# Two-layer trunk with chunked recurrent mixing, causal attention and wide MLP

A Trainium2 kernel in raw Bass, and a series of changes to it. Each change is traced through the code, then its result is given.

Each of two layers runs a mixer over eight column pairs and then an MLP, with every engine executing its own program and ordering itself by counted semaphores. The sync engine streams weight slots into a ring of four `raw` buffers, the Scalar engine makes the high half of each slot, the Vector engine and GpSimd make the low half, and the Tensor engine multiplies them in ticks of a quarter slot. Inside `mixer` the Tensor engine interleaves these ticks, through `fill`, with the small products of the recurrence in the banks `mb[0]` to `mb[3]`. Six levels build a triangular inverse in `mb[0]` and `mb[1]` from X, which the Vector engine reads out of `mb[2]` and `mb[3]`. A loop over four chunks of 64 tokens then carries the state `St`, after which the attention of the same pair is computed.

## The inputs

The reference program's inputs, by name, type and shape:

~~~text
x: float32 [1, 256, 2048]
norm_mix_pre: float32 [2, 2048]
norm_mix_post: float32 [2, 2048]
norm_mlp_pre: float32 [2, 2048]
norm_mlp_post: float32 [2, 2048]
w_in: float32 [2, 2048, 6400]
w_in_vres: float32 [1, 2048, 32]
shift_mu: float32 [2, 3328]
shift_mu_vres: float32 [1, 32]
decay_w0: float32 [2, 1024]
decay_w2: float32 [2, 64, 1024]
iclr_a0: float32 [2, 1024]
iclr_a2: float32 [2, 64, 1024]
vres_v0: float32 [1, 1024]
vres_v2: float32 [1, 32, 1024]
gate_g2: float32 [2, 128, 1024]
k_k: float32 [2, 1024]
k_a: float32 [2, 1024]
r_k: float32 [2, 16, 64]
lnx_gain: float32 [2, 1024]
lnx_bias: float32 [2, 1024]
w_out: float32 [2, 2048, 2048]
w_up: float32 [2, 2048, 8192]
w_down: float32 [2, 8192, 2048]
~~~

## The kernel

This version passes the check below. Parts that the changes do not touch are left out, as marked.

~~~python
from contextlib import ExitStack
import numpy as np
import concourse.bass as bass
from concourse import mybir
F32 = mybir.dt.float32
F32R = mybir.dt.float32r
I8 = mybir.dt.uint8
ALU = mybir.AluOpType
ACT = mybir.ActivationFunctionType
AX = mybir.AxisListType
P = 128
SEQ = 256
D = 2048
DEPTH = 2
KT = D // P
C = 1024
HEAD = 64
PAIRS = C // P
N_SHIFT = 3 * C + 256
N_IN = N_SHIFT + 3 * C
FF = 4 * D
CHUNK = 64
NCH = SEQ // CHUNK
VRES = 32
DECAY_C = 0.5 * float(np.exp(-0.5))
SHIFT = DECAY_C * CHUNK
EPS = 1e-6
LNX_EPS = 64e-5
SCALE = P ** -0.5
LEVELS = 6
ROUND = 4
SK = 4
LEAD = 3
NB = D // 512
OUT_SLOTS = ([(0, 0, 1), (0, 2, 3), (0, 8, 9), (0, 10, 11), (0, 4, 5), (0, 12, 13), (0, 6, 14), (1, 0, 1), (0, 15, 7)]
             + [(1, kt, kt + 1) for kt in range(2, KT, 2)]
             + [(nb, kt, kt + 1) for nb in (2, 3) for kt in range(0, KT, 2)])
OUT_END = (8, 15, 23, 31)
# ... lines 39 to 41 left out
NCONST = C_SCAN + NCH * (CHUNK + 1)
NFIRST = C_GRAM
# ... lines 44 to 70 left out
def trunk(nc, consts, levels, x, norm_mix_pre, norm_mix_post, norm_mlp_pre, norm_mlp_post, w_in, w_in_vres,
          shift_mu, shift_mu_vres, decay_w0, decay_w2, iclr_a0, iclr_a2, vres_v0, vres_v2,
          gate_g2, k_k, k_a, r_k, lnx_gain, lnx_bias, w_out, w_up, w_down, out):
    with ExitStack() as ctx:
        def sb(name, shape, dt=F32):
            return ctx.enter_context(nc.sbuf_tensor("b_" + name, shape, dt))
        def sem(name):
            return ctx.enter_context(nc.semaphore(name))
        bank = [ctx.enter_context(nc.psum_tensor(f"gemm_bank{i}", [P, 512], F32)) for i in range(4)]
        mb = [ctx.enter_context(nc.psum_tensor(f"mix_bank{i}", [P, 512], F32)) for i in range(4)]
# ... lines 81 to 108 left out
        AR = sb("AR", [P, 2, 2, P])
# ... lines 110 to 112 left out
        AKV = sb("AKV", [P, 2, P])
        Rb = sb("Rb", [P, 2, P])
        U = sb("U", [P, 2, P])
# ... lines 116 to 128 left out
        G = yof[:, 0:2048].rearrange("p (n g t) -> p n g t", n=4, g=4)
        TT = yof[:, 2048:2304].rearrange("p (n t) -> p n t", n=4)
        YT = yof[:, 2304:2560].rearrange("p (n t) -> p n t", n=4)
        X = yof[:, 2560:2816].rearrange("p (n t) -> p n t", n=4)
# ... lines 133 to 170 left out
        names = ["lw_in", "pair_done", "diffed", "shifted", "v_kept", "kk_sq", "lora_w", "lora_a", "lora_g", "lora_v",
# ... lines 172 to 174 left out
                 "bonus_sum", "bonus_ready", "turned", "tm_ready", "gram_sum", "gram_ready",
                 "n_sum", "x_ready", "yt_ready", "lev_sum", "tt_ready", "akv_sum", "akv_out", "r_sum", "r_out",
                 "u_sum", "u_out", "s_sum", "s_tmp", "s_out", "y_sum", "y_mean", "y_cen", "y_sq", "y_var", "y_root",
                 "y_rinv", "y_norm", "y_turned", "y_gain", "y_bonus", "y_scaled", "y_gated", "y_hi", "x_free",
# ... lines 179 to 188 left out
        N_SLOTS = k
        def runs(l):
            return [(0, 1, "first"), (1, 2, ""), (3, 1, "last")]
        def turn_bank(m, p):
            free = bank[0:2] if m == 0 else bank[2:4]
            return (mb + free + mb[0:2])[p]
        def turned_tile(m, kt):
            return turn_bank(m, kt // 2)[:, SEQ * (kt % 2):SEQ * (kt % 2) + SEQ]
        def block_cols(nb):
            return slice(512 * nb, 512 * nb + 512)
        def wait_alone(eng, semaphore, value):
            if not isinstance(value, int):
                value = eng.snap(eng.to_reg(value))
            eng.wait_ge(const_in, 32)
            eng.wait_ge(semaphore, value)
        def blocks(ap, lv, odd):
            dims = "p a" if len(ap.shape) == 3 else "p"
            ap = ap.rearrange(f"{dims} (n h b) -> {dims} n h b", h=2, b=1 << lv)
            return ap[:, :, :, odd, :] if dims == "p a" else ap[:, :, odd, :]
        def y_cols(w, u):
            at = CHUNK * u
            return mb[2 + w][:, at:at + CHUNK]
        def loop(eng, n, body):
            if n == 1:
                body(0)
            else:
                with eng.Fori(0, n) as i:
                    body(i)
        block = ctx.enter_context(nc.Block())
        @block.sync
        def _(sp):
            def fetch(k, d, parts):
                r = k % ROUND
                if not (isinstance(d, int) and k + 4 * d < ROUND):
                    sp.wait_ge(hi_done, k + 4 * d - ROUND + 1)
                    sp.wait_ge(lo_done, k + 4 * d - ROUND + 1)
                for a, b, src in parts:
                    sp.dma_start(raw[r][:, :, a:b], src).then_inc(landed[r], 32 // len(parts))
            def fetch_rows(k, d, parts):
                r = k % ROUND
                sp.wait_ge(hi_done, k + 4 * d - ROUND + 1)
                sp.wait_ge(lo_done, k + 4 * d - ROUND + 1)
                wide = raw[r][:, :, :].rearrange("p a b -> p (a b)").rearrange("p (k n) -> p k n", n=512)
                for a, b, src in parts:
                    sp.dma_start(wide[:, a:b, :], src).then_inc(landed[r], 32 // len(parts))
            def view(w):
                return w.rearrange("(kt p) n -> p kt n", p=P)
            def pair_group(l, k, d, i, g):
                w = view(w_in[l])
                a, b = ((0, C), (2 * C, N_SHIFT), (N_SHIFT + C, N_SHIFT + 2 * C))[g]
                for j in range(4):
                    kts = slice(SK * j, SK * j + SK)
                    fetch(k + j, d, [(0, P, w[:, kts, bass.ds(a + i * P, P)]),
                                     (P, 2 * P, w[:, kts, bass.ds(b + i * P, P)])])
            sp.dma_start(cst[:, 0:NFIRST], consts[:, 0:NFIRST]).then_inc(first_in, 16)
            for j, g in enumerate((norm_mix_pre, norm_mix_post, norm_mlp_pre, norm_mlp_post)):
                sp.dma_start(tm[32 * j:32 * j + 32, 0, 2, :],
                             g.rearrange("l (a b) -> (l a) b", b=P)).then_inc(gain_in, 16)
            for nb in range(NB):
                sp.dma_start(xt[:, :, block_cols(nb)],
                             x[0].rearrange("(u p) f -> p u f", p=P)[:, :, block_cols(nb)]).then_inc(x_in[nb], 16)
            def late_constants():
                sp.dma_start(cst[:, NFIRST:], consts[:, NFIRST:]).then_inc(const_in, 16)
                sp.dma_start(qr[:, :, :].rearrange("p a b -> p (a b)")[:, 0:CHUNK * LEVELS],
                             levels).then_inc(const_in, 16)
            for l in range(DEPTH):
# ... lines 255 to 271 left out
                def turn(i):
                    pair_group(l, k + 8, i * 3, i, 2)
                    for g in range(2):
                        pair_group(l, k + 12 + 4 * g, i * 3, i + 1, g)
# ... lines 276 to 289 left out
                        def up_turn(i):
                            for j in range(8):
                                fetch(k + j, qq * 16 + i * 2,
                                      [(0, 256, up[:, SK * (j % 4):SK * (j % 4) + SK,
                                                   bass.ds(qq * D + i * 512 + 256 * (j // 4), 256)])])
                        loop(sp, 4, up_turn)
                        def down_turn(i):
                            for j in range(8):
                                fetch_rows(k + 32 + j, qq * 16 + i * 2,
                                           [(0, 2, down[:, bass.ds(qq * KT + 2 * j, 2), bass.ds(i * 512, 512)])])
# ... lines 300 to 308 left out
        def _(pool):
# ... lines 310 to 316 left out
            for l in range(DEPTH):
# ... lines 318 to 322 left out
                for at, src, n in rows:
                    pool.dma_start(stage[at:at + n, l, :], src.rearrange("(a b) -> a b", b=P)).then_inc(prm_in, 16)
                if l:
                    pool.dma_start(stage[MU_V:MU_V + 1, l, 0:VRES],
                                   shift_mu_vres[l - 1:l, :]).then_inc(prm_in, 16)
            def pair_weights(l, i):
                cols = bass.ds(i * P, P)
                pool.dma_start(lw[0:64, 0, :], decay_w2[l][:, cols]).then_inc(e["lw_in"], 16)
                pool.dma_start(lw[64:128, 0, :], iclr_a2[l][:, cols]).then_inc(e["lw_in"], 16)
                pool.dma_start(lw[:, 1, :], gate_g2[l][:, cols]).then_inc(e["lw_in"], 16)
                if l:
                    pool.dma_start(lw[0:VRES, 2, :], vres_v2[l - 1][:, cols]).then_inc(e["lw_in"], 16)
            pair_weights(0, 0)
            def unit(l, i, n, tiles, slot, after):
                pool.wait_ge(tile_out, tiles - 2)
                pool.wait_ge(e["x_free"], n + 1)
# ... lines 339 to 341 left out
                for j in range(2):
# ... lines 343 to 345 left out
                    nc.gpsimd.tensor_tensor(wlo[at][:, :], raw[at][:, :, :].rearrange("p a b -> p (a b)"),
                                            whi[at][:, :].bitcast(F32), ALU.subtract).then_inc(lo_done, 1)
                pool.wait_ge(e["pair_done"], n + 1)
                pool.wait_ge(tile_out, tiles)
# ... lines 350 to 367 left out
            def fetch_gain_row(m, gain):
                for nb in range(NB):
                    pool.dma_start(gain_row[nb], gain[block_cols(nb)].unsqueeze(0).to_broadcast([P, 512]))\
                        .then_inc(gain_row_in, 16)
# ... lines 372 to 384 left out
        def _(pe):
# ... lines 386 to 401 left out
            def group(k, d, tiles, act, b0, after={}):
                if not (isinstance(tiles, int) and tiles <= 0):
                    pe.wait_ge(tile_out, tiles)
                for kt in range(KT):
                    tick(k + kt // SK, d, kt % SK, act, kt, b0, kt == 0, kt == KT - 1)
                    if kt in after:
                        after[kt]()
# ... lines 409 to 439 left out
            def first_group(m, k, b0):
                for p in range(6 if m else 8):
                    turn_pair(m, p)
                for kt in range(KT):
                    pe.wait_ge(h_lo, KT * m + kt + 1)
                    tick(k + kt // SK, 0, kt % SK, hT, kt, b0, kt == 0, kt == KT - 1)
                    if m and kt in (2, 4):
                        turn_pair(m, 6 + kt // 4)
            def spread(m):
                pe.wait_ge(x_diag, m + 1)
                mm(mb[0][:, 0:P], ones, sh[:, 0, 0:P], start=True, stop=True)
                mm(mb[0][:, P:2 * P], ones, sh[:, 0, P:2 * P], start=True, stop=True).then_inc(x_spread, 1)
            def pair_ticks(a, b, k, d, tiles):
                for x in range(a, b):
                    g, kt = x // KT, x % KT
                    if kt == 0:
                        pe.wait_ge(tile_out, tiles + 2 * (g == 2))
                    tick(k + x // SK, d, x % SK, hT, kt, (2, 0, 2)[g], kt == 0, kt == KT - 1)
# ... lines 458 to 466 left out
            pe.wait_ge(first_in, 16)
            stage = tm[:, :, :, :].rearrange("p a b c -> p (a b) c")
            pe.wait_ge(gain_in, 64)
            turned(mb[1][:, 0:P], stage[:, 2, :], ident).then_inc(gain_turned, 1)
            def key_norms(n):
                pe.wait_ge(e["kk_sq"], n + 1)
                mm(mb[0][:, SEQ:2 * SEQ], blk, rn[:, :], start=True, stop=True).then_inc(e["n2_sum"], 1)
            def mixer(l, i, n, tiles, fill, more=True):
                V = n + 1
# ... lines 476 to 484 left out
                if l:
                    mm(mb[3][:, 0:SEQ], lw[0:VRES, 2, :], lact[0:VRES, 2, :], start=True,
                       stop=True).then_inc(e["lora_v"], 1)
                fill(7)
                pe.wait_ge(e["t1_ready"], V)
                if l:
                    pe.wait_ge(e["v_tanh"], V - PAIRS)
                mm(mb[3][:, SEQ:2 * SEQ], blk, t1[:, :], start=True, stop=True).then_inc(e["bonus_sum"], 1)
                fill(4)
                pe.wait_ge(e["w_tanh"], V)
                pe.wait_ge(e["a_tanh"], V)
# ... lines 496 to 498 left out
                for u in range(2):
                    for a, src in enumerate((btl[:, u, :], ktl[:, u, :], sh[:, 2, P * u:P * u + P])):
                        m = turned(mb[u][:, P * a:P * a + P], src, ident)
                    m.then_inc(e["turned"], 1)
                fill(3)
                for u in range(2):
                    pe.wait_ge(e["bonus_ready"] if u else e["g_out"], V)
                    pe.wait_ge(e["tm_ready"], 2 * n + u + 1)
                    for src, cols in ((ktl, slice(0, 256)), (btl, slice(256, 512))):
                        for h in range(2):
                            hs = slice(HEAD * h, HEAD * h + HEAD)
                            ar = AR[hs, u, :, :].rearrange("p a b -> p (a b)")
                            m = mm(mb[(2 * h + u + 2) % 4][:, cols], src[hs, u, :], ar, start=True, stop=True)
                            if src is btl:
                                m.then_inc(e["gram_sum"], 1)
                    fill(3 if u else 2)
                pe.wait_ge(e["gram_ready"], 4 * n + 4)
                for unit in range(4):
                    h, u = unit // 2, unit % 2
                    at = P * u + HEAD * h
                    m = mm(mb[1][:, at:at + HEAD], G[:, unit, 0, :], tm[:, u, 2, HEAD * h:HEAD * h + HEAD],
                           start=True, stop=True)
                m.then_inc(e["akv_sum"], 1)
                halves = (slice(0, CHUNK), slice(CHUNK, P))
                for u in range(2):
                    for j in range(2):
                        for h in range(2):
                            hs = slice(HEAD * h, HEAD * h + HEAD)
                            m = mm(y_cols(h, u)[halves[j ^ h], :], AR[hs, u, 0, halves[j ^ h]],
                                   btl[hs, u, halves[j ^ h]], start=u == 0, stop=False, skip_group_check=True)
                m.then_inc(e["n_sum"], 1)
                for w in range(2):
                    if w:
                        wait_alone(pe, e["akv_out"], V)
                    for u in range(2):
                        for half in halves:
                            mm(mb[w][half, CHUNK * u:CHUNK * u + CHUNK], ident[half, half], G[half, 2 * w + u, 2, half],
                               start=u == 0, stop=False, skip_group_check=True)
                for lv in range(LEVELS):
                    for w in range(2):
                        wait_alone(pe, e["x_ready"], 2 * LEVELS * n + 2 * lv + w + 1)
                        if lv:
                            wait_alone(pe, e["yt_ready"], 2 * (LEVELS - 1) * n + 2 * lv + w - 1)
                        for u in range(2):
                            unit = 2 * w + u
                            old = (lambda half: YT[half, unit, :]) if lv else (lambda half: G[half, unit, 2, half])
                            if lv < LEVELS - 1:
                                for half in halves:
                                    mm(blocks(y_cols(w, u)[half, :], lv, 0), old(half),
                                       blocks(X[half, unit, :], lv, 0), start=False, stop=False, skip_group_check=True)
                            for half in halves:
                                m = mm(mb[w][half, CHUNK * u:CHUNK * u + CHUNK], X[half, unit, :], old(half),
                                       start=False, stop=lv == LEVELS - 1, skip_group_check=True)
                        m.then_inc(e["lev_sum"], 1)
                wait_alone(pe, e["tt_ready"], 2 * n + 2)
                for c in range(NCH):
                    u, rows = c // 2, slice(CHUNK * (c % 2), CHUNK * (c % 2) + CHUNK)
                    if c:
                        pe.wait_ge(e["s_out"], (NCH - 1) * n + c)
                        mm(mb[0][rows, 0:P], AR[:, u, 0, rows], St[:, c, :], start=True,
                           stop=True).then_inc(e["r_sum"], 1)
                        fill(1)
                        wait_alone(pe, e["r_out"], (NCH - 1) * n + c)
                    rhs = Rb if c else AKV
                    for h in range(2):
                        hs = slice(HEAD * h, HEAD * h + HEAD)
                        m = mm(mb[0][rows, P + HEAD * h:P + HEAD * h + HEAD], TT[rows, 2 * h + u, :],
                               rhs[rows, u, hs], start=True, stop=True)
                    m.then_inc(e["u_sum"], 1)
                    m = mm(mb[3][rows, P * u:P * u + P], AR[:, u, 1, rows], St[:, c, :], start=True, stop=False,
                           skip_group_check=True)
                    if c == 0:
                        m.then_inc(e["x_free"], 1)
                    if c < NCH - 1:
                        mm(mb[2][:, 0:P], tm[rows, u, 1, :], tm[rows, u, 2, :], start=True, stop=False)
                    fill(1 if c else 2)
                    pe.wait_ge(e["u_out"], NCH * n + c + 1)
                    if c < NCH - 1:
                        mm(mb[2][:, 0:P], tm[rows, u, 0, :], U[rows, u, :], start=False,
                           stop=True).then_inc(e["s_sum"], 1)
                    if c % 2:
                        for h in range(2):
                            hs = slice(HEAD * h, HEAD * h + HEAD)
                            at = P * u + HEAD * h
                            mm(mb[3][:, at:at + HEAD], G[:, 2 * h + u, 1, :], tm[:, u, 2, hs], start=False,
                               stop=False, skip_group_check=True)
                            m = mm(mb[3][:, at:at + HEAD], G[:, 2 * h + u, 3, :], U[:, u, hs], start=False,
                                   stop=True, skip_group_check=True)
                        m.then_inc(e["y_sum"], 1)
                    if 0 < c < NCH - 1:
                        fill(1)
                fill(3)
                pe.wait_ge(e["roped"], V)
                mm(mb[1][:, 0:P], qr[:, 0, 0:P], qr[:, 1, 0:P], start=True, stop=True)
                mm(mb[1][:, P:3 * P], qr[:, 0, P:2 * P], qr[:, 1, :], start=True,
                   stop=True).then_inc(e["score_sum"], 1)
                fill(2)
                pe.wait_ge(e["masked"], V)
                for u in range(2):
                    m = turned(mb[1][:, P * u:P * u + P], zt[:, 5, 1 + P * u:1 + P * u + P], ident)
                m.then_inc(e["va_turned"], 1)
                if more:
                    key_norms(n + 1)
                fill(3)
                pe.wait_ge(e["probs"], V)
                for j in range(3):
                    m = turned(mb[2][:, P * j:P * j + P], sm[:, P * j:P * j + P], ident)
                m.then_inc(e["p_turned"], 1)
                fill(2)
                pe.wait_ge(e["va_out"], V)
                pe.wait_ge(e["p_out"], V)
                mm(mb[1][:, 0:2 * P], vt[:, 0, :], pt[:, 0:2 * P], start=True, stop=False)
                mm(mb[1][:, P:2 * P], vt[:, 1, :], pt[:, 2 * P:3 * P], start=False, stop=True).then_inc(e["o_sum"], 1)
                fill(2)
                if more:
                    pe.wait_ge(e["n2_root"], V + 1)
                pe.wait_ge(e["y_norm"], V)
                for u in range(2):
                    m = turned(mb[0][:, P * u:P * u + P], yn[:, u, :], ident)
                m.then_inc(e["y_turned"], 1)
                fill(48)
            for l in range(DEPTH):
                k, t = start[l, "lora"]
                first_group(2 * l, k, 2 * (1 - l))
                if l == 0:
                    pe.wait_ge(prm_in, 16 * (8 + 8 + 2))
                    for j in range(2):
                        m = turned(mb[2][:, P * j:P * j + P], stage[:, j, :], ident)
                    m.then_inc(prm_turned, 1)
# ... lines 628 to 644 left out
                def filler(ticks, end):
                    at = [0]
                    def fill(m):
                        ticks(at[0], min(end, at[0] + m))
                        at[0] = min(end, at[0] + m)
                    return fill
                if l:
                    pe.wait_ge(e["pair_done"], PAIRS + 1)
                key_norms(PAIRS * l)
                loop(pe, PAIRS - 1, lambda i: mixer(l, i, PAIRS * l + i, t + 4 + i * 6, filler(
                    lambda a, b: pair_ticks(a, b, k + 8, i * 3, t + 4 + i * 6), 48)))
# ... lines 656 to 673 left out
                Y = 40 * l + 8
# ... lines 675 to 677 left out
                        def up_turn(i):
                            for g in range(2):
                                pe.wait_ge(y_out, Y + qq * 8 - 2 * (1 - g))
                                group(k + 4 * g, qq * 16 + i * 2, t + 2 * g - 2 + qq * 16 + i * 4, hT, 2 * g)
# ... lines 682 to 700 left out
        def _(act):
# ... lines 702 to 710 left out
            def halves(k, d, tiles, b0, n=2):
                act.wait_ge(slot_used, k + 4 * d + 1)
                if not (isinstance(tiles, int) and tiles <= 0):
                    act.wait_ge(tile_out, tiles)
                for b in range(n):
                    f(xl[:, b, :], bank[b0 + b][:, SEQ:2 * SEQ], ACT.Copy).then_inc(half_out, 1)
            def group(k, d, tiles, b0, skip=0):
                for j in range(skip, 4):
                    hi(k + LEAD + j, d)
                halves(k + 3, d, tiles, b0)
# ... lines 721 to 728 left out
            def y_square(m, nb, u, src):
                f(junk(hT, nb, u), src, ACT.Square, accum_out=nrm[:, 4 * u + nb:4 * u + nb + 1]).then_inc(sq_y, 1)
            def x_norm(m, gain, k):
                def tiles(a, b):
                    for kt in range(a, b):
                        act.wait_ge(h_turned, 8 * m + kt // 2 + 1)
                        f(hT[:, kt, 0, :], turned_tile(m, kt), ACT.Copy, scale=gain(kt)).then_inc(h_hi, 1)
                def root():
                    act.wait_ge(tot_x, m + 1)
                    f(nrm[:, 22:24], nrm[:, 20:22], ACT.Sqrt, bias=col_eps, scale=1.0 / D).then_inc(root_x, 1)
# ... lines 739 to 764 left out
            def y_root(m):
                act.wait_ge(tot_y, m + 1)
                f(nrm[:, 18:20], nrm[:, 16:18], ACT.Sqrt, bias=col_eps, scale=1.0 / D).then_inc(root_y, 1)
            def gain(l, which):
                return lambda j: prm[:, 2, 32 * which + 16 * l + j:32 * which + 16 * l + j + 1]
            def key_norms(n):
                act.wait_ge(e["n2_sum"], n + 1)
                f(rn[:, :], mb[0][:, SEQ:2 * SEQ], ACT.Sqrt).then_inc(e["n2_root"], 1)
            def mixer(l, i, n, tiles, step, finish, more=True):
                V = n + 1
                half = lambda c: drv[:, l, bass.ds(c + i, 1)]
                step(-1)
                finish(-1)
                act.wait_ge(e["lora_w"], V)
                f(eN[:, :, :].rearrange("p a b -> p (a b)"), mb[0][:, 0:SEQ], ACT.Tanh, bias=half(HALF),
# ... lines 780 to 784 left out
                    f(xs[:, 0, :], mb[3][:, 0:SEQ], ACT.Tanh, bias=half(HALF + 16), scale=0.5).then_inc(e["v_tanh"], 1)
                act.wait_ge(e["cum_ready"], V)
                f(eP[:, :, :], cs[:, :, :], ACT.Exp, bias=col_shift).then_inc(e["e_pos"], 1)
                f(eN[:, :, :], cs[:, :, 1:], ACT.Exp, bias=col_nshift, scale=-1.0).then_inc(e["e_neg"], 1)
                f(eC[:, :], cs[:, :, CHUNK], ACT.Exp).then_inc(e["e_chunk"], 1)
                step(0)
                act.wait_ge(e["lora_g"], V)
                f(gs[:, :], mb[2][:, 0:SEQ], ACT.Copy).then_inc(e["g_out"], 1)
                step(1)
                for u in range(2):
                    act.wait_ge(e["turned"], 2 * n + u + 1)
                    f(tm[:, u, :, :].rearrange("p a b -> p (a b)"), mb[u][:, 0:384], ACT.Copy)\
                        .then_inc(e["tm_ready"], 1)
                step(2)
                step(3)
                finish(0)
                act.wait_ge(e["akv_sum"], V)
                f(AKV[:, :, :].rearrange("p a b -> p (a b)"), mb[1][:, 0:256], ACT.Copy).then_inc(e["akv_out"], 1)
                for lv in range(1, LEVELS):
                    for w in range(2):
                        act.wait_ge(e["lev_sum"], 2 * LEVELS * n + 2 * lv - 1 + w)
                        f(YT[:, 2 * w:2 * w + 2, :], mb[w][:, 0:P].rearrange("p (a b) -> p a b", a=2),
                          ACT.Copy).then_inc(e["yt_ready"], 1)
                for c in range(NCH):
                    u, rows = c // 2, slice(CHUNK * (c % 2), CHUNK * (c % 2) + CHUNK)
                    act.wait_ge(e["u_sum"], NCH * n + c + 1)
                    f(U[rows, u, :], mb[0][rows, P:2 * P], ACT.Copy).then_inc(e["u_out"], 1)
                    if c == 0:
                        act.wait_ge(tile_out, tiles + 2)
                        for a, b in ((0, 64), (64, 0)):
                            f(xs[a:a + 64, :, :], zt[b:b + 64, 3:5, 1:SEQ + 1], ACT.Copy).then_inc(e["swapped"], 1)
                    if c == 1:
                        step(4)
                    if c == 2:
                        step(5)
                    if c == 3:
                        step(6)
                        finish(1)
                        step(7)
                        act.wait_ge(e["nmax"], V)
                        for a, (x0, x1) in enumerate(((0, P), (P, 3 * P))):
# ... lines 826 to 834 left out
                act.wait_ge(e["y_var"], V)
                f(small[:, 4:8], small[:, 4:8], ACT.Sqrt, bias=col_lnx, scale=1.0 / HEAD).then_inc(e["y_root"], 1)
                if more:
                    key_norms(n + 1)
                def attention_hi():
                    act.wait_ge(e["o_sum"], V)
                    f(mT[:, bass.ds(PAIRS + i, 1), 0, :], mb[1][:, 0:256].unsqueeze(1),
                      ACT.Copy).then_inc(e["o_hi"], 1)
                if not more:
                    attention_hi()
                step(8)
                step(9)
                if more:
                    attention_hi()
                step(10)
                act.wait_ge(e["y_gated"], V)
                f(mT[:, bass.ds(i, 1), 0, :], yf[:, :].unsqueeze(1), ACT.Copy).then_inc(e["y_hi"], 1)
# ... lines 852 to 854 left out
            for l in range(DEPTH):
# ... lines 856 to 870 left out
                def turn(i):
                    def finish(g):
                        halves(k + 11 + 4 * g, i * 3, t + 4 + 2 * g + i * 6, (2, 2, 0)[g + 1])
                    mixer(l, i, PAIRS * l + i, t + 4 + i * 6, lambda j: hi(k + 8 + j + LEAD, i * 3), finish)
                key_norms(PAIRS * l)
                loop(act, PAIRS - 1, turn)
                def finish(g):
                    if g < 1:
                        halves(k + 95 + 4 * g, 0, t + 46 + 2 * g, 2)
# ... lines 880 to 891 left out
                for q0, nq, kind in runs(l):
                    def quarter(q):
                        qq = q + q0
                        def up_turn(i, skip=0):
                            for g in range(2):
                                T = t + 2 * g + qq * 16 + i * 4
# ... lines 898 to 908 left out
                        def down_turn(i):
                            for j in range(16):
                                hi(k + 32 + j + LEAD, qq * 16 + i * 4)
                        def last_block(nb):
                            for j in range(8):
                                hi(k + 32 + 8 * nb + j + LEAD, qq * 16)
                            for u in range(2):
                                act.wait_ge(y_out, 40 * l + 8 + qq * 8 + 2 * nb + u + 1)
                                y_square(2 * l + 1, nb, u, yt[:, u, block_cols(nb)])
# ... lines 918 to 925 left out
        def _(dve):
            tt, ts, stt = nc.vector.tensor_tensor, nc.vector.tensor_scalar, nc.vector.scalar_tensor_tensor
            flat = lambda ap: ap.rearrange("p a b -> p (a b)")
            def lo(k, d=0):
                if isinstance(d, int) and k + 4 * d >= N_SLOTS:
                    return
                r = k % ROUND
                dve.wait_ge(hi_done, k + 4 * d + 1)
                tt(wlo[r][:, :], flat(raw[r][:, :, :]), whi[r][:, :].bitcast(F32), ALU.subtract).then_inc(lo_done, 1)
            def sums(tiles, b0, dest, n=2):
                for b in range(n):
                    dve.wait_ge(half_out, tiles + b + 1)
                    tt(dest(b), bank[b0 + b][:, 0:SEQ], xl[:, b, :], ALU.add).then_inc(tile_out, 1)
            def splits(k, d, skip=0):
                for j in range(skip, 4):
                    lo(k + LEAD + j, d)
            def y_total(m):
                nc.vector.tensor_reduce(nrm[:, 16:18], nrm[:, 0:8].rearrange("p (a b) -> p a b", b=NB), AX.X,
                                        ALU.add).then_inc(tot_y, 1)
            def x_update(m, nb):
                for u in range(2):
                    stt(xt[:, u, block_cols(nb)], yt[:, u, block_cols(nb)], nrm[:, 24 + u:25 + u],
                        xt[:, u, block_cols(nb)], ALU.mult, ALU.add).then_inc(x_new, 1)
# ... lines 949 to 957 left out
                def tiles(a, b):
                    for kt in range(a, b):
                        dve.wait_ge(h_hi, KT * m + kt // 2 * 2 + 2)
                        stt(hT[:, kt, 1, :], turned_tile(m, kt), gain(kt), hT[:, kt, 0, :].bitcast(F32), ALU.mult,
                            ALU.subtract).then_inc(h_lo, 1)
# ... lines 963 to 999 left out
            def x_scale(m):
                dve.wait_ge(x_spread, m // 2 + 1)
                nc.vector.tensor_copy(rx[:, :], mb[0][:, 0:SEQ]).then_inc(rx_ready, 1)
                dve.wait_ge(rx_ready, m // 2 + 1)
            def gain(l, which):
                return lambda j: prm[:, 2, 32 * which + 16 * l + j:32 * which + 16 * l + j + 1]
            def key_norms(l, i, n):
                col = lambda c: prm[:, l, bass.ds(c + i, 1)]
                for m, j in enumerate((1, 0)):
                    dve.wait_ge(e["diffed"], 3 * n + m + 1)
                    stt(sh[:, j, :], dsh[:, j, :], col(MU + PAIRS * j), zt[:, j, 1:], ALU.mult,
                        ALU.add).then_inc(e["shifted"], 1)
                dve.wait_ge(e["shifted"], 3 * n + 1)
                stt(rn[:, :], sh[:, 1, :], drv[:, l, bass.ds(KK2 + i, 1)], sh[:, 1, :], ALU.mult,
                    ALU.mult).then_inc(e["kk_sq"], 1)
            def mixer(l, i, n, tiles, step, finish, more=True):
                V = n + 1
# ... lines 1017 to 1057 left out
                tt(flat(btl[:, :, :]), ta[:, :], flat(eN[:, :, :]), ALU.mult).then_inc(e["scaled"], 1)
                step(0)
                step(1)
                dve.wait_ge(e["bonus_sum"], V)
                if l:
                    dve.wait_ge(e["v_ready"], V - PAIRS)
                tt(t1[:, :], mb[3][:, SEQ:2 * SEQ], sh[:, 2, :], ALU.mult).then_inc(e["bonus_ready"], 1)
                step(2)
                for at, unit in enumerate((0, 2, 1, 3)):
                    dve.wait_ge(e["gram_sum"], 4 * n + at + 1)
                    halves = lambda ap: ap.rearrange("p (a b) -> p a b", a=2)
                    tt(halves(flat(G[:, unit, :, :])), halves(mb[(unit + 2) % 4][:, :]),
                       cst[:, C_GRAM:C_GRAM + 256].unsqueeze(1).to_broadcast([P, 2, 256]),
                       ALU.mult).then_inc(e["gram_ready"], 1)
                def bonus_gate():
                    dve.wait_ge(e["g_out"], V)
                    dve.wait_ge(e["bonus_ready"], V)
                    stt(t1[:, :], t1[:, :], col(LB), gs[:, :], ALU.add, ALU.mult).then_inc(e["y_bonus"], 1)
                def norm_gate():
                    dve.wait_ge(e["y_bonus"], V)
                    ts(gs[:, :], gs[:, :], col(LG), None, ALU.mult).then_inc(e["y_gain"], 1)
                def rope_cos(j):
                    dve.wait_ge(tile_out, tiles + 2)
                    tt(qr[:, j, :], zt[:, 3 + j, 1:], cst[:, C_COS:C_COS + SEQ], ALU.mult).then_inc(e["roped_c"], 1)
                gap = (None, lambda: finish(0), bonus_gate, norm_gate, lambda: rope_cos(0), lambda: rope_cos(1))
                dve.wait_ge(e["n_sum"], V)
                for lv in range(LEVELS):
                    for w in range(2):
                        if lv:
                            dve.wait_ge(e["lev_sum"], 2 * LEVELS * n + 2 * lv - 1 + w)
                        tt(X[:, 2 * w:2 * w + 2, :], mb[2 + w][:, 0:P].rearrange("p (a b) -> p a b", a=2),
                           lvl[:, lv, :].unsqueeze(1).to_broadcast([P, 2, CHUNK]), ALU.mult).then_inc(e["x_ready"], 1)
                    if lv:
                        gap[lv]()
                for w in range(2):
                    dve.wait_ge(e["lev_sum"], 2 * LEVELS * n + 2 * LEVELS - 1 + w)
                    tt(TT[:, 2 * w:2 * w + 2, :], mb[w][:, 0:P].rearrange("p (a b) -> p a b", a=2),
                       cst[:, C_ID2:C_ID2 + CHUNK].unsqueeze(1).to_broadcast([P, 2, CHUNK]),
                       ALU.add).then_inc(e["tt_ready"], 1)
                dve.wait_ge(e["akv_out"], V)
                dve.wait_ge(e["e_chunk"], V)
                for c in range(NCH):
                    u, rows = c // 2, slice(CHUNK * (c % 2), CHUNK * (c % 2) + CHUNK)
                    if c:
                        dve.wait_ge(e["r_sum"], (NCH - 1) * n + c)
                        tt(Rb[rows, u, :], mb[0][rows, 0:P], AKV[rows, u, :], ALU.add).then_inc(e["r_out"], 1)
                    if c == 0:
                        step(3)
                    if c == 1:
                        dve.wait_ge(e["swapped"], 2 * n + 2)
                        tt(xs[:, :, :], xs[:, :, :],
                           cst[:, C_SIN:C_SIN + SEQ].unsqueeze(1).to_broadcast([P, 2, SEQ]),
                           ALU.mult).then_inc(e["roped_s"], 1)
                        dve.wait_ge(e["roped_c"], 2 * n + 2)
                        dve.wait_ge(e["roped_s"], V)
                        tt(qr[:, :, :], qr[:, :, :], xs[:, :, :], ALU.add).then_inc(e["roped"], 1)
                    if c == 2:
                        step(4)
                    if c < NCH - 1:
                        dve.wait_ge(e["s_sum"], (NCH - 1) * n + c + 1)
                        stt(Stmp, mb[2][:, 0:P], eC[:, c:c + 1], blk, ALU.mult,
                            ALU.mult).then_inc(e["s_tmp"], 1)
                        dve.wait_ge(e["s_tmp"], (NCH - 1) * n + c + 1)
                        stt(St[:, c + 1, :], St[:, c, :], eC[:, c:c + 1], Stmp, ALU.mult,
                            ALU.add).then_inc(e["s_out"], 1)
                        if c < NCH - 2:
                            dve.wait_ge(e["s_out"], (NCH - 1) * n + c + 1)
                step(5)
                finish(1)
                step(6)
                dve.wait_ge(e["score_sum"], V)
                tt(sm[:, :], mb[1][:, 0:384], cst[:, C_CAUS:C_CAUS + 384], ALU.add).then_inc(e["masked"], 1)
# ... lines 1130 to 1133 left out
                ts(small[:, 10:12], small[:, 8:10], -SCALE, None, ALU.mult).then_inc(e["nmax"], 1)
                if more:
                    key_norms(l, i + 1, n + 1)
                step(7)
                dve.wait_ge(e["expd"], 2 * n + 2)
                nc.vector.reciprocal(small[:, 14:16], small[:, 12:14]).then_inc(e["rsum"], 1)
                dve.wait_ge(e["rsum"], V)
                ts(sm[:, 0:P], sm[:, 0:P], small[:, 14:15], None, ALU.mult)
                ts(sm[:, P:3 * P], sm[:, P:3 * P], small[:, 15:16], None, ALU.mult).then_inc(e["probs"], 1)
                ys = mb[3][:, 0:256].rearrange("p (a b) -> p a b", b=HEAD)
                y4 = flat(yn[:, :, :]).rearrange("p (a b) -> p a b", b=HEAD)
                wide = lambda ap: ap.unsqueeze(2).to_broadcast([P, 4, HEAD])
                dve.wait_ge(e["y_sum"], 2 * n + 2)
                nc.vector.tensor_reduce(small[:, 0:4], ys, AX.X, ALU.add).then_inc(e["y_mean"], 1)
                dve.wait_ge(e["y_mean"], 2 * n + 1)
                ts(small[:, 0:4], small[:, 0:4], 1.0 / HEAD, None, ALU.mult).then_inc(e["y_mean"], 1)
                dve.wait_ge(e["y_mean"], 2 * n + 2)
                tt(y4, ys, wide(small[:, 0:4]), ALU.subtract).then_inc(e["y_cen"], 1)
                dve.wait_ge(e["y_sq"], V)
                nc.vector.tensor_reduce(small[:, 4:8], flat(ysq[:, :, :]).rearrange("p (a b) -> p a b", b=HEAD),
                                        AX.X, ALU.add).then_inc(e["y_var"], 1)
                dve.wait_ge(e["y_root"], V)
# ... lines 1156 to 1158 left out
                def attention_lo():
                    dve.wait_ge(e["o_hi"], V)
                    tt(mT[:, bass.ds(PAIRS + i, 1), 1, :], mb[1][:, 0:256].unsqueeze(1),
                       mT[:, bass.ds(PAIRS + i, 1), 0, :].bitcast(F32), ALU.subtract).then_inc(e["o_lo"], 1)
                if not more:
                    attention_lo()
                step(8)
                dve.wait_ge(e["y_turned"], V)
                dve.wait_ge(e["y_gain"], V)
# ... lines 1168 to 1181 left out
            def parameters():
                dve.wait_ge(const_in, 32)
                nc.vector.tensor_copy(flat(lvl[:, :, :]),
                                      flat(qr[:, :, :])[:, 0:CHUNK * LEVELS]).then_inc(lvl_ready, 1)
                dve.wait_ge(lvl_ready, 1)
                dve.wait_ge(prm_turned, 1)
# ... lines 1188 to 1199 left out
            for l in range(DEPTH):
# ... lines 1201 to 1222 left out
                def place(g):
                    return lambda b: zt[:, 2 * g + b, 1:]
# ... lines 1225 to 1228 left out
                def turn(i):
                    def finish(g):
                        sums(t + 4 + 2 * g + i * 6, (2, 2, 0)[g + 1], place((1, 2, 0)[g + 1]))
                    def step(j):
                        if j == 0:
                            dve.wait_ge(lo_done, k + 8 + LEAD + i * 12)
                        lo(k + 8 + j + LEAD, i * 3)
                    mixer(l, i, PAIRS * l + i, t + 4 + i * 6, step, finish)
                key_norms(l, 0, PAIRS * l)
                loop(dve, PAIRS - 1, turn)
                def finish(g):
                    if g < 1:
                        sums(t + 46 + 2 * g, 2, place(g + 2))
                def step(j):
                    if j == 0:
                        dve.wait_ge(lo_done, k + 92 + LEAD)
                    if j < 10:
                        lo(k + 92 + j + LEAD)
# ... lines 1247 to 1262 left out
                for q0, nq, kind in runs(l):
                    def quarter(q):
                        qq = q + q0
                        def up_turn(i, first=False):
                            for g in range(2):
# ... lines 1268 to 1270 left out
                                T = t + 2 * g + qq * 16 + i * 4
                                M = 64 * l + 2 * g + qq * 16 + i * 4
# ... lines 1273 to 1292 left out
                        def add_block(i, odd):
                            for u in range(2):
# ... lines 1295 to 1298 left out
                                at = yt[:, u, bass.ds(i * 1024 + 512 * odd, 512)]
                                tt(at, at, bank[2 * odd + u][:, :], ALU.add).then_inc(y_out, 1)
                        def down_turn(i):
                            for odd in range(2):
                                for j in range(8):
                                    lo(k + 32 + 8 * odd + j + LEAD, qq * 16 + i * 4)
                                add_block(i, odd)
# ... lines 1306 to 1327 left out
_INS = ["x", "norm_mix_pre", "norm_mix_post", "norm_mlp_pre", "norm_mlp_post", "w_in", "w_in_vres", "shift_mu",
        "shift_mu_vres", "decay_w0", "decay_w2", "iclr_a0", "iclr_a2", "vres_v0", "vres_v2", "gate_g2", "k_k", "k_a",
        "r_k", "lnx_gain", "lnx_bias", "w_out", "w_up", "w_down"]
def kernel(**inputs):
# ... lines 1332 to 1338 left out
    args = [nc.dram_tensor(name, a.shape, mybir.dt.from_np(a.dtype), kind="ExternalInput").ap()
            for name, a in arrays.items()]
    out = nc.dram_tensor("out_0", (1, SEQ, D), F32, kind="ExternalOutput").ap()
# ... lines 1342 to 1345 left out
~~~

## The check

Each version is built for the chip and then run in the instruction-level simulator with its race detector on. The run must end, and the outputs must be finite and agree with the reference within bounds. A version can fail by a data race (a PSUM bank conflict among them), a semaphore race, a deadlock, NaN or inf, wrong values, a read of memory that it has not written, or a refusal by the build. The simulator fills memory that was never written with NaN and refuses most reads of bytes that still belong to an earlier tile.

## Change 1, to the kernel above

~~~diff
--- before.py
+++ after.py
@@ -206,7 +206,7 @@
             ap = ap.rearrange(f"{dims} (n h b) -> {dims} n h b", h=2, b=1 << lv)
             return ap[:, :, :, odd, :] if dims == "p a" else ap[:, :, odd, :]
         def y_cols(w, u):
-            at = CHUNK * u
+            at = (0, 256)[w] + CHUNK * u
             return mb[2 + w][:, at:at + CHUNK]
         def loop(eng, n, body):
             if n == 1:
@@ -550,6 +550,7 @@
                                 m = mm(mb[w][half, CHUNK * u:CHUNK * u + CHUNK], X[half, unit, :], old(half),
                                        start=False, stop=lv == LEVELS - 1, skip_group_check=True)
                         m.then_inc(e["lev_sum"], 1)
+                pe.wait_ge(e["akv_out"], V)
                 wait_alone(pe, e["tt_ready"], 2 * n + 2)
                 for c in range(NCH):
                     u, rows = c // 2, slice(CHUNK * (c % 2), CHUNK * (c % 2) + CHUNK)
@@ -1085,7 +1086,8 @@
                     for w in range(2):
                         if lv:
                             dve.wait_ge(e["lev_sum"], 2 * LEVELS * n + 2 * lv - 1 + w)
-                        tt(X[:, 2 * w:2 * w + 2, :], mb[2 + w][:, 0:P].rearrange("p (a b) -> p a b", a=2),
+                        at = 256 * w
+                        tt(X[:, 2 * w:2 * w + 2, :], mb[2 + w][:, at:at + P].rearrange("p (a b) -> p a b", a=2),
                            lvl[:, lv, :].unsqueeze(1).to_broadcast([P, 2, CHUNK]), ALU.mult).then_inc(e["x_ready"], 1)
                     if lv:
                         gap[lv]()
~~~

The change moves the w = 1 columns of y_cols to 256 onwards in mb[3], reads X from matching offsets on the Vector engine, and adds a wait on e["akv_out"] before the chunk loop. Two things are to be checked: whether mb[3][:, 256:384] holds nothing live while the levels use it, and whether the slice read into X covers exactly the columns y_cols names for each w.

`mb[3][:, SEQ:2 * SEQ]` first holds the bonus product, and the Tensor engine waits for `e["bonus_ready"]` before the `u == 1` gram overwrites the whole bank. `pe.wait_ge(e["gram_ready"], 4 * n + 4)` then shows that the Vector engine has copied all four grams into `G`. The chunk loop writes only columns 0:256 of `mb[3]`, after `e["x_ready"]` has counted the last X. Columns 256:384 are free for the levels.

For w = 1, `y_cols` names 256:320 and 320:384, and `at = 256 * w` reads 256:384. For w = 0 both sides are columns 0:128 of `mb[2]`. `halves[j ^ h]` covers both row halves. The `start=u == 0` matmul clears the written bits of the whole bank on its quadrants, as the Trainium skill's page "PSUM — Partial Sum Buffer" states, so the u = 1 columns overwrite the old gram.

The added wait repeats `wait_alone(pe, e["akv_out"], V)`, which the Tensor engine has already passed at w = 1. It cannot block.

Verdict: it passes the check.

Result: the version passed the check.

## Change 2, to the kernel above

~~~diff
--- before.py
+++ after.py
@@ -550,6 +550,8 @@
                                 m = mm(mb[w][half, CHUNK * u:CHUNK * u + CHUNK], X[half, unit, :], old(half),
                                        start=False, stop=lv == LEVELS - 1, skip_group_check=True)
                         m.then_inc(e["lev_sum"], 1)
+                    if 0 < lv < LEVELS - 1:
+                        fill(1)
                 wait_alone(pe, e["tt_ready"], 2 * n + 2)
                 for c in range(NCH):
                     u, rows = c // 2, slice(CHUNK * (c % 2), CHUNK * (c % 2) + CHUNK)
@@ -571,7 +573,7 @@
                         m.then_inc(e["x_free"], 1)
                     if c < NCH - 1:
                         mm(mb[2][:, 0:P], tm[rows, u, 1, :], tm[rows, u, 2, :], start=True, stop=False)
-                    fill(1 if c else 2)
+                    fill(1)
                     pe.wait_ge(e["u_out"], NCH * n + c + 1)
                     if c < NCH - 1:
                         mm(mb[2][:, 0:P], tm[rows, u, 0, :], U[rows, u, :], start=False,
@@ -1087,6 +1089,8 @@
                             dve.wait_ge(e["lev_sum"], 2 * LEVELS * n + 2 * lv - 1 + w)
                         tt(X[:, 2 * w:2 * w + 2, :], mb[2 + w][:, 0:P].rearrange("p (a b) -> p a b", a=2),
                            lvl[:, lv, :].unsqueeze(1).to_broadcast([P, 2, CHUNK]), ALU.mult).then_inc(e["x_ready"], 1)
+                    if lv == 3:
+                        step(3)
                     if lv:
                         gap[lv]()
                 for w in range(2):
@@ -1101,8 +1105,6 @@
                     if c:
                         dve.wait_ge(e["r_sum"], (NCH - 1) * n + c)
                         tt(Rb[rows, u, :], mb[0][rows, 0:P], AKV[rows, u, :], ALU.add).then_inc(e["r_out"], 1)
-                    if c == 0:
-                        step(3)
                     if c == 1:
                         dve.wait_ge(e["swapped"], 2 * n + 2)
                         tt(xs[:, :, :], xs[:, :, :],
~~~

The change adds fill(1) after four of the levels, makes the fill at c == 0 one tick, and moves the Vector engine's step(3) from c == 0 to lv == 3. Two things are to be checked: whether step(3) finds its hi_done count posted without needing later Vector work, and whether the ticks issued before e["r_sum"] of c == 2 need only slots split before step(4).

`step(3)` splits slot k + 14 and waits for `hi_done` at k + 15 + 12i. The Scalar engine makes that high half in its own `step(3)`, ahead of the copy that raises `e["akv_out"]`, and its queue is strict FIFO by the Trainium skill's page "PSUM — Partial Sum Buffer". The Vector engine reaches lv == 3 after `e["lev_sum"]` at 12n + 6, which the Tensor engine raises behind `wait_alone(pe, e["akv_out"], V)`. The count is posted by then and needs no later Vector work.

Tick x uses slot k + 8 + x // 4. Slot k + 15 belongs to `step(4)`, which follows the wait for `e["r_sum"]` of c == 2. The printed fills ahead of that product are 7 + 4 + 3 + 2 + 3 = 19, four in the levels, one at c == 0 and three at c == 1, which makes 27. Tick 26 uses slot k + 14.

Ticks 19 to 22, in the levels, use slots k + 12 and k + 13, split by `step(1)` and `step(2)` before the levels. Ticks 24 to 26 use slot k + 14, split at lv == 3. No tick waits for a split that waits for it. The `wlo` buffer that the earlier `step(3)` overwrites last held slot k + 10, ticks 8 to 11, which the Tensor engine issued ahead of the levels.

Verdict: it passes the check.

Result: the version passed the check.

## Change 3, to the kernel above

~~~diff
--- before.py
+++ after.py
@@ -609,6 +609,8 @@
                 pe.wait_ge(e["p_out"], V)
                 mm(mb[1][:, 0:2 * P], vt[:, 0, :], pt[:, 0:2 * P], start=True, stop=False)
                 mm(mb[1][:, P:2 * P], vt[:, 1, :], pt[:, 2 * P:3 * P], start=False, stop=True).then_inc(e["o_sum"], 1)
+                if more:
+                    key_norms(n + 1)
                 fill(2)
                 if more:
                     pe.wait_ge(e["n2_root"], V + 1)
@@ -797,7 +799,6 @@
                         .then_inc(e["tm_ready"], 1)
                 step(2)
                 step(3)
-                finish(0)
                 act.wait_ge(e["akv_sum"], V)
                 f(AKV[:, :, :].rearrange("p a b -> p (a b)"), mb[1][:, 0:256], ACT.Copy).then_inc(e["akv_out"], 1)
                 for lv in range(1, LEVELS):
~~~

The change adds a second key_norms(n + 1) call on the Tensor engine after e["o_sum"] and removes finish(0) from the Scalar engine's mixer. Two things are to be checked: whether e["n2_sum"] and mb[0][:, SEQ:2 * SEQ] still pair each Scalar-engine read with one completed matmul, and whether half_out still reaches every count that sums waits for in the Vector engine's finish(0).

`key_norms(n + 1)` is now issued after `e["masked"]` and again after `e["o_sum"]`, and each call adds 1 to `e["n2_sum"]`. The Scalar engine reads `mb[0][:, SEQ:2 * SEQ]` once, at n + 2. The second call's own wait is on `e["kk_sq"]`, not on that read, so it can overwrite the bank during it, and the next turn's count is met early. The pairing is broken, but both calls lie after the levels.

In the mixer, `halves` adds 2 to `half_out` per call. `finish(-1)` leaves it at t + 4 + 6i, and the Vector engine's `finish(0)`, called by `gap[1]` at lv == 1, needs t + 5 + 6i. The Scalar engine's next call is `finish(1)`, at c == 3.

At lv == 1 the Vector engine has raised `e["x_ready"]` to 12n + 4. The Tensor engine finishes level 1, with `e["lev_sum"]` at 12n + 4, and waits at lv == 2 for `e["x_ready"]` at 12n + 5. The Scalar engine waits at lv == 3 for `e["lev_sum"]` at 12n + 5. Vector waits for Scalar, Scalar for Tensor, Tensor for Vector. This closes in the first turn, before either `key_norms(n + 1)`.

Verdict: it deadlocks.

Result: the version deadlocked.

~~~text
DeadlockException: Deadlock detected!
simulate(): machine quiescent with 7 timeline(s) still parked — deadlock:
  Core 0: DVE waits for ACT, ACT waits for PE, PE waits for DVE.
  The program has branches, so an instruction said to be still to come may never run.
  Core 0: DVE is stuck at I-11697 (TensorTensor, kernel.py:939): half_out (Sem107) is 6 and must be >= 7. ACT I-8943 (Activation, kernel.py:718) adds 1 on each pass of its loop, and ACT is stuck in that loop at I-9020; 48 more instructions would add to it.
  Core 0: ACT is stuck at I-9020 (Activation, kernel.py:807): m_lev_sum (Sem196) is 4 and must be >= 5. PE I-2614 (Matmult, kernel.py:550) adds 1 on each pass of its loop, and PE is stuck in that loop at I-14938; 47 more instructions would add to it.
[cut]
~~~

## Change 4, on top of change 2

~~~diff
--- before.py
+++ after.py
@@ -550,8 +550,6 @@
                                 m = mm(mb[w][half, CHUNK * u:CHUNK * u + CHUNK], X[half, unit, :], old(half),
                                        start=False, stop=lv == LEVELS - 1, skip_group_check=True)
                         m.then_inc(e["lev_sum"], 1)
-                    if 0 < lv < LEVELS - 1:
-                        fill(1)
                 wait_alone(pe, e["tt_ready"], 2 * n + 2)
                 for c in range(NCH):
                     u, rows = c // 2, slice(CHUNK * (c % 2), CHUNK * (c % 2) + CHUNK)
~~~

The change removes the fill(1) after the levels, keeping one tick at c == 0 and the Vector engine's step(3) at lv == 3. Two things are to be checked: whether the Tensor engine issues enough ticks before its wait on e["masked"] for finish(1) to complete, and whether step(3) at lv == 3 finds its hi_done count posted without needing later Vector work.

The Scalar engine's `finish(1)` is `halves(k + 15, ...)` and waits for `slot_used` at k + 16 + 12i, which covers the turn's slots k + 8 to k + 15, or 32 ticks. The Vector engine's `finish(1)` needs its `half_out` and stands ahead of `e["masked"]`. The printed fills before the Tensor engine's wait on `e["masked"]` are 19 before the levels, one at c == 0, three at c == 1, three at c == 2, two at c == 3, then 3 and 2: 33 in all.

Ticks 28 to 31 use slot k + 15, split by `step(4)` at c == 2. Tick 32 uses slot k + 16, split by `step(5)` ahead of the Vector engine's `finish(1)`, and its `tile_out` count of `tiles + 2` comes from `finish(0)` at lv == 1. So the 32 ticks get through and `finish(1)` completes.

`step(3)` waits for `hi_done` at k + 15 + 12i. The Scalar engine runs its `step(3)` before raising `e["akv_out"]`, and the Tensor engine waits for that at V before any level. lv == 3 follows `e["lev_sum"]` at 12n + 6, so the high half needs nothing further from the Vector engine.

Verdict: it passes the check.

Result: the version passed the check.

## Change 5, on top of change 4

~~~diff
--- before.py
+++ after.py
@@ -571,7 +571,7 @@
                         m.then_inc(e["x_free"], 1)
                     if c < NCH - 1:
                         mm(mb[2][:, 0:P], tm[rows, u, 1, :], tm[rows, u, 2, :], start=True, stop=False)
-                    fill(1)
+                    fill(1 if c else 2)
                     pe.wait_ge(e["u_out"], NCH * n + c + 1)
                     if c < NCH - 1:
                         mm(mb[2][:, 0:P], tm[rows, u, 0, :], U[rows, u, :], start=False,
~~~

The change makes the fill at c == 0 two ticks again, with the Vector engine's step(3) still at lv == 3. Two things are to be checked: whether the ticks issued before e["r_sum"] of c == 2 need only slots split before step(4), and whether step(3) overwrites its wlo buffer only after the Tensor engine has finished with the slot held there.

Tick x uses slot k + 8 + x // 4. The printed fills ahead of `e["r_sum"]` of c == 2 are 7 + 4 + 3 + 2 + 3 = 19 before the levels, two at c == 0 and three at c == 1, 24 in all. Tick 23 uses slot k + 13, split by `step(2)` before the gram copies. Slot k + 15, which `step(4)` splits after that `e["r_sum"]`, begins at tick 28. None of the 24 ticks reaches it.

`step(3)` splits slot k + 14 into `wlo[r]`, and with `ROUND = 4` that buffer last held slot k + 10, ticks 8 to 11. The 19 ticks before the levels include them. The Vector engine gets to lv == 3 after `e["lev_sum"]` at 12n + 6, raised by a level 2 matmul, and the Trainium skill's page "TensorE: Matmul & The Clock Gate" states that matmuls complete in program order. Ticks 8 to 11 are done before the buffer is overwritten.

Before the wait on `e["masked"]` the printed fills add up to 34, above the 32 ticks that the Scalar engine's `finish(1)` needs.

Verdict: it passes the check.

Result: the version passed the check.
